# A change to a kernel

A Trainium2 kernel in Tile. Each change is traced through the code before it is run; then its result is given, and at the end why.

## The inputs

From the reference program:

~~~python
D_MODEL = 1024
BATCH = 1
SEQ = 1024
DEPTH = 1
N_MIXERS = 4
QBLOCK = 128
NORM_EPS = 1e-6
NEG_BIG = -1e30
F32 = jnp.float32
DA_HEADS = 8
DA_HEAD_DIM = 64
DA_IN_WIDTH = 3 * DA_HEADS * 2 * DA_HEAD_DIM
NSA_HEADS = 16
NSA_KV_GROUPS = 2
NSA_HEAD_DIM = 64
NSA_QBLOCK = 64
CMP_BLOCK = 32
CMP_STRIDE = 16
CMP_HIDDEN = 256
SEL_BLOCK = 64
N_SELECT = 8
WINDOW = 512
NSA_IN_WIDTH = NSA_HEADS * NSA_HEAD_DIM + 6 * NSA_KV_GROUPS * NSA_HEAD_DIM + 3 * NSA_HEADS
GDN_HEADS = 8
GDN_HEAD_DIM = 128
GDN_CHUNK = 64
GDN_IN_WIDTH = 4 * GDN_HEADS * GDN_HEAD_DIM + 2 * GDN_HEADS
CONV_WIDTH = 4
LRU_WIDTH = D_MODEL
LRU_BLOCKS = 4
LRU_C = 8.0
N_GROUPS = 4
EXPERTS_PER_GROUP = 4
N_EXPERTS = N_GROUPS * EXPERTS_PER_GROUP
TOP_K_IN_GROUP = 2
D_EXPERT = 512
kernel_name = 'hybrid_interleaved_diffattn_nsa_gdn_rglru_hmoe'
~~~

The reference program's inputs, by name, type and shape:

~~~text
x: float32 [1, 1024, 1024]
norm_mix: float32 [1, 1024]
norm_ffn: float32 [1, 1024]
da_w_in: float32 [1, 1024, 3072]
da_q_norm: float32 [1, 64]
da_k_norm: float32 [1, 64]
da_lambda_q1: float32 [1, 64]
da_lambda_k1: float32 [1, 64]
da_lambda_q2: float32 [1, 64]
da_lambda_k2: float32 [1, 64]
da_subln: float32 [1, 128]
da_w_out: float32 [1, 1024, 1024]
nsa_w_in: float32 [0, 1024, 1840]
nsa_q_norm: float32 [0, 64]
nsa_k_norm: float32 [0, 3, 64]
nsa_cmp_pos: float32 [0, 2, 32, 64]
nsa_cmp_w1: float32 [0, 2, 2048, 256]
nsa_cmp_w2: float32 [0, 2, 256, 64]
nsa_w_out: float32 [0, 1024, 1024]
gdn_w_in: float32 [0, 1024, 4112]
gdn_conv_w: float32 [0, 4, 3072]
gdn_a_log: float32 [0, 8]
gdn_dt_bias: float32 [0, 8]
gdn_out_norm: float32 [0, 128]
gdn_w_out: float32 [0, 1024, 1024]
lru_w_in: float32 [0, 1024, 2048]
lru_conv_w: float32 [0, 4, 1024]
lru_conv_b: float32 [0, 1024]
lru_w_a: float32 [0, 4, 256, 256]
lru_b_a: float32 [0, 1024]
lru_w_x: float32 [0, 4, 256, 256]
lru_b_x: float32 [0, 1024]
lru_lambda: float32 [0, 1024]
lru_w_out: float32 [0, 1024, 1024]
moe_w_group: float32 [1, 1024, 4]
moe_b_group: float32 [1, 4]
moe_w_router: float32 [1, 1024, 16]
moe_b_router: float32 [1, 16]
moe_w_gate: float32 [1, 16, 1024, 512]
moe_w_up: float32 [1, 16, 1024, 512]
moe_w_down: float32 [1, 16, 512, 1024]
~~~

## The kernel

This version passes the check below. Parts that the changes do not touch are left out, as marked.

~~~python
from contextlib import ExitStack
import concourse.bass as bass
import concourse.tile as tile
from concourse import mybir
from concourse._compat import with_exitstack
F32 = mybir.dt.float32
F32R = mybir.dt.float32r
BF = mybir.dt.bfloat16
I32 = mybir.dt.int32
AF = mybir.ActivationFunctionType
OP = mybir.AluOpType
AX = mybir.AxisListType
PSUM = bass.MemoryType.PSUM
DRAM = bass.MemoryType.DRAM
T = 1024
D = 1024
H = 8
NT = T // 128
NK = D // 128
LAMBDA_INIT = 0.2
EPS = 1e-6
NE = 16
FE = 512
CAP = 140
REM = CAP - 128
XW = D + NE
RSQRT_MAGIC = 0x5F3759DF
@with_exitstack
def trunk_layer_kernel(ctx, tc, a, out, dbg=None):
    nc = tc.nc
    vec, act, pool, pe, sp = nc.vector, nc.scalar, nc.gpsimd, nc.tensor, nc.sync
    ctx.enter_context(tc.manual_schedule())
    cst = ctx.enter_context(tc.tile_pool(name="cst", bufs=1))
    dram = ctx.enter_context(tc.tile_pool(name="dram", bufs=1, space=DRAM))
    def f(ap):
        return ap.bitcast(F32)
    uid = [0]
    def rsqrt(src, n, pl, tag, eng=None, bufs=2):
        eng = eng or pool
        t = pl.tile([128, 2, n], F32, name="rs_" + tag, bufs=bufs)
        y, u = t[:, 0], t[:, 1]
        eng.tensor_scalar(y.bitcast(I32), src.bitcast(I32), -0.5, float(RSQRT_MAGIC), op0=OP.mult, op1=OP.add)
        for _ in range(3):
            eng.tensor_mul(u, y, y)
            if eng is pool:
                eng.tensor_mul(u, u, src)
                eng.tensor_scalar(u, u, -0.5, 1.5, op0=OP.mult, op1=OP.add)
                eng.tensor_mul(y, y, u)
            else:
                eng.scalar_tensor_tensor(u, u, -0.5, src, op0=OP.mult, op1=OP.mult)
                eng.scalar_tensor_tensor(y, u, 1.5, y, op0=OP.add, op1=OP.mult)
        return y
    ident = cst.tile([128, 128], F32, name="ident")
# ... lines 54 to 56 left out
    o_dram = dram.tile([H - 2, 128, T], F32, name="o_dram")
    xn_dram = dram.tile([T, XW], F32, name="xn_dram")
    xin = a["x"].rearrange("b (t p) d -> (b t) p d", p=128)
    w_in = a["da_w_in"].rearrange("o (c p) (s h e) -> p (o c) s h e", p=128, s=3, h=H)
    big = ctx.enter_context(tc.tile_pool(name="big", bufs=8))
    wp = ctx.enter_context(tc.tile_pool(name="wp", bufs=11))
    def big_tile(shape, dt, name):
        return big.tile(shape, dt, name=name, tag="b8")
    def w_tile(shape, dt, name):
        return wp.tile(shape, dt, name=name, tag="w")
    rt = ctx.enter_context(tc.tile_pool(name="rt", bufs=1))
    wr = rt.tile([128, NK, 20], F32, name="wr")
    b20 = rt.tile([128, 20], F32, name="b20")
    gcol = rt.tile([128, NK], F32, name="gcol")
    ramp = rt.tile([128, 4], F32, name="ramp")
    before = rt.tile([128, 128], BF, name="before")
    ones = rt.tile([128, 128], BF, name="ones")
    slot1 = rt.tile([128, CAP], BF, name="slot1")
    tokp = rt.tile([128, NT, 4], BF, name="tokp")
    dump = rt.tile([128, 2], F32, name="dump")
    rmask = rt.tile([128, 4], F32, name="rmask")
    thr = rt.tile([128, 8], F32, name="thr")
    rank1 = rt.tile([128, NT, NE], F32, name="rank1")
    cnt1 = rt.tile([128, NE], F32, name="cnt1")
    ia = rt.tile([128, NE, 4], F32, name="ia")
    ir = rt.tile([128, 4, 4], F32, name="ir")
    gidx = rt.tile([128, NE + 4], I32, name="gidx")
    sidx = rt.tile([128, NE + 4], I32, name="sidx")
    nround = rt.tile([128, 1], I32, name="nround")
    def routing_constants():
# ... lines 87 to 101 left out
        pool.affine_select(before, ones, pattern=[[1, 128]], compare_op=OP.is_gt, fill=0.0,
                           base=0, channel_multiplier=-1)
        pool.memset(rmask, 1.0)
        pool.affine_select(rmask, rmask, pattern=[[-REM, 4]], compare_op=OP.is_ge, fill=0.0,
                           base=0, channel_multiplier=1)
        pool.affine_select(rmask, rmask, pattern=[[REM, 4]], compare_op=OP.is_ge, fill=0.0,
                           base=REM - 1, channel_multiplier=-1)
        pool.iota(tokp[:, :, 0], pattern=[[1, NT]], base=0, channel_multiplier=0, **imp)
        pool.iota(tokp[:, :, 1], pattern=[[0, NT]], base=0, channel_multiplier=1, **imp)
# ... lines 111 to 113 left out
    def index_masks(t):
        pm = w_tile([128, NE * CAP], BF, "pm")
        def main(e):
            vec.tensor_scalar(pm[:, e * 128:e * 128 + 128], slot1[:, :128], rank1[:, t, e:e + 1], None,
                              op0=OP.is_equal)
        def rem():
            vec.tensor_tensor(pm[:, NE * 128:].rearrange("p (b j s) -> p b j s", b=4, j=4),
                              slot1[:, None, None, 128:].to_broadcast([128, 4, 4, REM]),
                              rank1[:, t].rearrange("p (j b) -> p b j", b=4)[:, :, :, None].to_broadcast([128, 4, 4, REM]),
                              op=OP.is_equal)
        return pm, [lambda: main(order[0]), rem] + [lambda e=e: main(e) for e in order[1:]]
    def index_add(t, pm, ps_pool, tag, first, part=None):
        ps = ps_pool.tile([128, NE + 4, 4], F32, name="ix", tag=tag, bufs=1)
        lo, hi = {None: (0, NE), 0: (0, 1), 1: (1, NE)}[part]
        for e in range(lo, hi):
            pe.matmul(ps[:, e], lhsT=pm[:, e * 128:e * 128 + 128], rhs=tokp[:, t], start=True, stop=True)
        if part != 1:
            for b in range(4):
                m = NE * 128 + b * 4 * REM
                pe.matmul(ps[:4 * REM, NE + b], lhsT=pm[:, m:m + 4 * REM], rhs=tokp[:, t], start=True, stop=True)
        if first:
            vec.tensor_copy(ia, ps[:, :NE])
            vec.tensor_copy(ir[:4 * REM], ps[:4 * REM, NE:])
        else:
            vec.tensor_add(ia[:, lo:hi], ps[:, lo:hi], ia[:, lo:hi])
            if part != 1:
                vec.tensor_add(ir[:4 * REM], ps[:4 * REM, NE:], ir[:4 * REM])
    def gather_index(lo, hi):
        src, p = (ia[:, lo:hi], 128) if hi <= NE else (ir, 4 * REM)
        u = rt.tile([128, NE], F32, name="ixu", bufs=2)[:p, :hi - lo]
        vec.scalar_tensor_tensor(u, src[:p, :, 0], 128.0, src[:p, :, 1], op0=OP.mult, op1=OP.add)
        vec.tensor_copy(gidx[:p, lo:hi], u)
    def scatter_index():
        for p, lo, n, src in ((128, 0, NE, ia), (4 * REM, NE, 4, ir)):
            u = rt.tile([128, 2, NE], F32, name="ixs", bufs=2)
            tok, d = u[:p, 0, :n], u[:p, 1, :n]
            vec.scalar_tensor_tensor(tok, src[:p, :, 0], 128.0, src[:p, :, 1], op0=OP.mult, op1=OP.add)
            vec.tensor_scalar(d, src[:p, :, 2], dump[:p, 1:2], dump[:p, 0:1], op0=OP.mult, op1=OP.add)
            vec.tensor_add(sidx[:p, lo:lo + n], tok, d)
    hT = {}
    es_ps, es_att = ExitStack(), ExitStack()
    if True:
        psS = es_ps.enter_context(tc.tile_pool(name="psS", bufs=2, space=PSUM))
        psQ = es_ps.enter_context(tc.tile_pool(name="psQ", bufs=1, space=PSUM))
        att = es_att.enter_context(tc.tile_pool(name="att", bufs=1))
        bias = att.tile([128, T], F32, name="bias")
# ... lines 160 to 163 left out
        W = {}
        WC = ((0, 3), (3, 6), (6, 8))
        def load_w(h):
            for j, (c0, c1) in enumerate(WC):
                if j < 2:
                    r = w_tile([128, 3, 384], F32, "wraw")
                else:
                    r = att.tile([128, 2, 384], F32, name="wraw2")
                for c in range(c0, c1):
                    sp.dma_start(r[:, c - c0].rearrange("p (s e) -> p s e", s=3), w_in[:, c, :, h, :])
                W["r", h, j] = r
        def split_w(h, c):
            j = c // 3
            if c % 3 == 0:
                W["H", h, j] = w_tile([128, 3, 384], F32R, "wH")
                W["L", h, j] = w_tile([128, 3, 384], F32R, "wL")
            wh, wl, r = W["H", h, j][:, c % 3], W["L", h, j][:, c % 3], W["r", h, j][:, c % 3]
            g = gm[:, c:c + 1]
            act.activation(wh, r, AF.Copy, scale=g)
            vec.scalar_tensor_tensor(wl, r, g, f(wh), op0=OP.mult, op1=OP.subtract)
        xt, RX = {}, {}
        def load_x(t):
            xt[t] = w_tile([128, D], F32, "xraw")
            sp.dma_start(xt[t], xin[t])
        def norm_x(tiles, eng):
            n = len(tiles)
            ss = att.tile([128, 2], F32, name="ssx", bufs=2)[:, :n]
            for i, t in enumerate(tiles):
                sq = att.tile([128, D], F32, name="sqx", tag="pdT", bufs=2)
                act.activation(sq, xt[t], AF.Square, accum_out=ss[:, i:i + 1])
            eng.tensor_scalar(ss, ss, 1.0 / D, EPS, op0=OP.mult, op1=OP.add)
            r = rsqrt(ss, n, att, f"x{n}", eng, 8)
            for i, t in enumerate(tiles):
                RX[t] = r[:, i:i + 1]
        def transpose_x(t):
# ... lines 199 to 201 left out
            if t % 2 and t < 4:
                p8 = psS.tile([128, NK, 128], F32, name="tp8", tag="sc")
            for g in range(2):
                ps = p8[:, 4 * g:4 * g + 4] if t % 2 and t < 4 else psQ.tile([128, 4, 128], F32, name="tp", bufs=2)
# ... lines 206 to 213 left out
        gm8 = att.tile([NK, 128], F32, name="gm8")
        sp.dma_start(gm8, a["norm_mix"].rearrange("o (c p) -> (o c) p", p=128))
        gm = att.tile([128, NK], F32, name="gm")
        gq = att.tile([128, 2], F32, name="gq")
        sub08 = cst.tile([128, 1], F32, name="sub08")
        nlam = cst.tile([128, 1], F32, name="nlam")
        AH, AL, KM, VV = {}, {}, {}, {}
        QK, SS = {}, {}
        LEAD = 4
        def qkv(h, t, part):
            if part == 0:
                if h == 0 and t < LEAD and t % 2:
                    qkv.ps = psQ.tile([128, 384], F32, name="qkv", tag="po", bufs=1)
                elif (8 * h + t >= LEAD and (t - LEAD) % NT in (0, 2)):
                    qkv.ps = psS.tile([128, 384], F32, name="qkv", tag="sc")
                else:
                    qkv.ps = psQ.tile([128, 384], F32, name="qkv", tag="qkv", bufs=1)
            ps = qkv.ps
            for c in range(4 * part, 4 * part + 4):
                for x, w in ((0, "H"), (0, "L"), (1, "H")):
                    pe.matmul(ps, lhsT=hT[t][:, x, c], rhs=W[w, h, c // 3][:, c % 3],
                              start=(c == 0 and x == 0 and w == "H"), stop=(c == 7 and x == 1))
            if part == 1:
                rs = RX[t]
                if t % 2 == 0:
                    QK[h, t // 2] = att.tile([128, 2, 4, 64], F32, name="qk", bufs=2)
                    SS[h, t // 2] = att.tile([128, 2, 4], F32, name="ssq", bufs=2)
                qk = QK[h, t // 2][:, t % 2]
                act.activation(qk.rearrange("p a b -> p (a b)"), ps[:, :256], AF.Copy, scale=rs)
                v = att.tile([128, 2, 128], F32R, name="vHL", bufs=13)
                vb = att.tile([128, 128], BF, name="vb", bufs=13)
# ... lines 245 to 247 left out
                sq = att.tile([128, 4, 64], F32, name="sqk")
# ... lines 249 to 251 left out
        QN = {}
        def qk_norm(h, p):
            ss = SS.pop((h, p)).rearrange("p a b -> p (a b)")
            pool.tensor_scalar(ss, ss, 1.0 / 64, EPS, op0=OP.mult, op1=OP.add)
            rs = rsqrt(ss, 8, att, "qk").rearrange("p (a b) -> p a b", a=2)
            qk = QK.pop((h, p))
            qn = att.tile([128, 2, 4, 2, 64], F32, name="qn")
            QN[h, p] = qn
            for j in range(2):
                pool.tensor_mul(qn[:, j], qk[:, j][:, :, None, :].to_broadcast([128, 4, 2, 64]),
                                rs[:, j][:, :, None, None].to_broadcast([128, 4, 2, 64]))
        def qk_transpose(h, p):
            qn = QN.pop((h, p))
            if p == 0:
                KM[h] = att.tile([128, 2, T], F32R, name="KM")
            ahp = att.tile([128, 2, 2, 128], F32R, name="AH", bufs=2)
            alp = att.tile([128, 2, 2, 128], F32R, name="AL", bufs=2)
            both = []
            for j in range(2):
                ps = psQ.tile([128, 4, 128], F32, name="tp", bufs=2)
# ... lines 272 to 283 left out
        S, SC, PDT, OU, SM = {}, {}, {}, {}, {}
        def scores(h, t):
            w = 128 * (t + 1)
            n = 1 if w <= 512 else 2
            wc = w // n
            st = [att.tile([128, T], F32, name=f"st{c}", bufs=2 - c) for c in range(2)]
            S[h, t] = st[0]
            if h not in SM:
                SM[h] = att.tile([128, NT, 4], F32, name="sm", bufs=2)
            sm = SM[h][:, t]
            nm = att.tile([128, 2], F32, name="nm", bufs=2)
            tiles = []
            for c in range(2):
                if n == 2 or c == 0:
                    p2 = psS.tile([128, 2, 512], F32, name="sc")
                ps = p2 if n == 2 else p2[:, c:c + 1]
                tiles.append(ps)
                for k in range(n):
# ... lines 302 to 305 left out
        def biased(h, t, c):
            st, sm, nm, tiles, n, wc, w = SC[h, t]
            sv = st[c][:, :w].rearrange("p (n w) -> p n w", n=n)
            bv = bias[:, T - w:].rearrange("p (n w) -> p n w", n=n)
            vec.tensor_tensor_reduce(sv, tiles[c][:, :n, :wc], bv, -1.0, 3e38, OP.add, OP.min, nm[:, c:c + 1])
        def expo(h, t, c):
            st, sm, nm, tiles, n, wc, w = SC[h, t]
            act.activation(st[c][:, :w], st[c][:, :w], AF.Exp, scale=-1.0, bias=nm[:, c:c + 1],
                           accum_out=sm[:, c:c + 1])
        def combine(h, t):
            st, sm, nm, tiles, n, wc, w = SC.pop((h, t))
            vec.reciprocal(sm[:, 2:3], sm[:, 1:2])
            vec.scalar_tensor_tensor(sm[:, 3:4], sm[:, 0:1], nlam, sm[:, 2:3], op0=OP.mult, op1=OP.mult)
            vec.scalar_tensor_tensor(st[0][:, :w], st[1][:, :w], sm[:, 3:4], st[0][:, :w],
                                     op0=OP.mult, op1=OP.add)
        def pd_transpose(h, t):
            st = S.pop((h, t))
            ph = att.tile([128, NT, 128], F32R, name="pdH", tag="pdT", bufs=2)
            pl = att.tile([128, NT, 128], BF, name="pdL", bufs=2)
            PDT[h, t] = ph, pl
            for g in range(0, t + 1, 4):
                n = min(4, t + 1 - g)
                ps = psQ.tile([128, 4, 128], F32, name="tp", tag="po" if t < 4 else "tp", bufs=1 if t < 4 else 2)
                for k in range(n):
                    pe.transpose(ps[:, k], st[:, (g + k) * 128:(g + k + 1) * 128], ident)
                act.activation(ph[:, g:g + n], ps[:, :n], AF.Copy)
                vec.tensor_sub(pl[:, g:g + n], ps[:, :n], f(ph[:, g:g + n]))
        def pv(h, t):
            if h not in OU:
                OU[h] = {}, att.tile([128, NT], F32, name="sso", bufs=2)
            ou, sso = OU[h]
            if t % 4 == 0:
                ou[t // 4] = att.tile([128, 4, 128], F32, name="ou", bufs=3)
            ph, pl = PDT.pop((h, t))
            ps = psQ.tile([128, 2, 128], F32, name="po", bufs=1)
# ... lines 341 to 353 left out
            sq = att.tile([128, 128], F32, name="sqo")
            act.activation(sq, o, AF.Square, accum_out=sso[:, t:t + 1])
        ON = {}
        def o_norm(h):
            ou, sso = OU[h]
            sm = SM.pop(h)
            e = att.tile([128, 2, NT], F32, name="epso")
            pool.tensor_mul(e[:, 0], sm[:, :, 0], sm[:, :, 0])
            pool.tensor_scalar(e[:, 0], e[:, 0], EPS, None, op0=OP.mult)
            pool.tensor_scalar(e[:, 1], sso, 1.0 / 128, None, op0=OP.mult)
            pool.tensor_add(e[:, 0], e[:, 0], e[:, 1])
            r = rsqrt(e[:, 0], NT, att, "o")
            for g in range(2):
                pool.tensor_mul(ou[g], ou[g], r[:, 4 * g:4 * g + 4, None].to_broadcast([128, 4, 128]))
        def o_transpose(h):
            ou, sso = OU.pop(h)
            oT = att.tile([128, T], F32, name="oT")
            for g in range(2):
                ps = psQ.tile([128, 4, 128], F32, name="tp", bufs=2)
                for k in range(4):
                    pe.transpose(ps[:, k], ou[g][:, k], ident)
                act.activation(oT[:, 512 * g:512 * g + 512], ps.rearrange("p a b -> p (a b)"), AF.Copy,
                               scale=sub08)
            ON[h] = oT
            if h < H - 2:
                sp.dma_start(o_dram[h], oT)
# ... lines 380 to 382 left out
        def load_gain():
            R["gain"] = w_tile([128, D], F32, "gffn")
            g = a["norm_ffn"]
            sp.dma_start(R["gain"], bass.AP(tensor=g.tensor, offset=g.offset, ap=[[0, 128], [1, D]]))
        def load_wout(k):
            wo["r", k] = w_tile([128, 2, 512], F32, "woraw")
            c, d = 2 * (k % 4), 512 * (k // 4)
            sp.dma_start(wo["r", k], w_out[:, c:c + 2, d:d + 512])
        def split_wout(k):
            wo[k] = big_tile([128, 2, 2, 512], F32R, "wo")
            r = wo.pop(("r", k))
            act.activation(wo[k][:, 0], r, AF.Copy)
            vec.tensor_sub(wo[k][:, 1], r, f(wo[k][:, 0]))
        def load_o(t):
            ORAW[t] = att.tile([128, H - 2, 128], F32, name="oraw")
            sp.dma_start(ORAW[t], o_view[:, :H - 2, t * 128:(t + 1) * 128])
        def load_res(t):
            xr[t] = w_tile([128, D], F32, "xres")
            sp.dma_start(xr[t], xin[t])
        def prep_o(t):
            oh = w_tile([128, H, 128], F32R, "oH")
            r = ORAW.pop(t)
            ol = w_tile([128, H, 128], F32R, "oL")
            for dst, src in ((slice(0, H - 2), r), (slice(H - 2, H - 1), ON[H - 2][:, None, t * 128:(t + 1) * 128])):
                act.activation(oh[:, dst], src, AF.Copy)
                vec.tensor_sub(ol[:, dst], src, f(oh[:, dst]))
            ot[t] = oh, ol
        def o_norm1(t):
            ou, sso = OU[H - 1]
            s0 = SM[H - 1][:, t, 0:1]
            e = att.tile([128, 2], F32, name="eps1", bufs=2)
            pool.tensor_mul(e[:, 0:1], s0, s0)
            pool.tensor_scalar(e[:, 0:1], e[:, 0:1], EPS, None, op0=OP.mult)
            pool.tensor_scalar(e[:, 1:2], sso[:, t:t + 1], 1.0 / 128, None, op0=OP.mult)
            pool.tensor_add(e[:, 0:1], e[:, 0:1], e[:, 1:2])
            r = rsqrt(e[:, 0:1], 1, att, "o1")
            o = ou[t // 4][:, t % 4]
            pool.tensor_scalar(o, o, r, None, op0=OP.mult)
        def o_transpose1(t):
            ou, sso = OU[H - 1]
            oh, ol = ot[t]
            ps = psQ.tile([128, 4, 128], F32, name="tp", bufs=2)
            pe.transpose(ps[:, 0], ou[t // 4][:, t % 4], ident)
            act.activation(oh[:, H - 1], ps[:, 0], AF.Copy, scale=sub08)
            vec.scalar_tensor_tensor(ol[:, H - 1], ps[:, 0], sub08, f(oh[:, H - 1]),
                                     op0=OP.mult, op1=OP.subtract)
        def out_proj(t, half, c0=0, c1=NK):
            if c0 == 0:
                if t < 4 or half == 0:
                    out_proj.ps = psQ.tile([128, 512], F32, name="op", tag="qkv", bufs=1)
                else:
                    out_proj.ps = psS.tile([128, 512], F32, name="op", tag="sc")
            ps = out_proj.ps
            oh, ol = ot[t]
            hs = slice(512 * half, 512 * half + 512)
            for c in range(c0, c1):
                for o, w in ((oh, 0), (oh, 1), (ol, 0)):
                    pe.matmul(ps, lhsT=o[:, c], rhs=wo[4 * half + c // 2][:, w, c % 2],
                              start=(c == 0 and o is oh and w == 0), stop=(c == NK - 1 and o is ol))
            if c1 == NK:
                vec.tensor_add(xr[t][:, hs], ps, xr[t][:, hs])
        R = {}
        def square(t, half=None):
            if t not in R:
                R[t] = w_tile([128, XW], F32, "xn"), rt.tile([128, 2], F32, name="ss2", bufs=2)
            xn, ss = R[t]
            cs, k = (slice(0, D), 0) if half is None else (slice(512 * half, 512 * half + 512), half)
            junk = xn[:, cs] if half is None else R["T", t][0][:, 4:].rearrange("p a b -> p (a b)")
            act.activation(junk, xr[t][:, cs], AF.Square, accum_out=ss[:, k:k + 1])
        def residual(t):
            ot.pop(t)
            x2 = xr[t]
            sp.dma_start(out[t * 128:(t + 1) * 128], x2)
            if t == NT - 1:
                sp.dma_start(out[T:], x2)
                return
            square(t)
            xn, ss = R[t]
            pool.tensor_scalar(ss[:, 0:1], ss[:, 0:1], 1.0 / D, EPS, op0=OP.mult, op1=OP.add)
            R[t] = xn, rsqrt(ss[:, 0:1], 1, rt, "x2")
        def times_gain(t, x, q):
            pool.tensor_mul(R[t][0][:, :D].rearrange("p (c q) -> p c q", q=128)[:, :, q], x[:, :, q],
                            R["gain"].rearrange("p (q c) -> p c q", c=NK)[:, :, q])
        def route_x(t, halves=(0, 1)):
            if 0 in halves:
                if t < 5:
                    xT = att.tile([128, NK, 128], F32, name="x2T", tag="pdT", bufs=2)
                else:
                    xT = w_tile([128, NK, 128], F32, "x2T")
                R["T", t] = xT, psS.tile([128, NK, 128], F32, name="tp8", tag="sc")
            xT, ps = R["T", t]
            for k in range(4 * halves[0], 4 * halves[-1] + 4):
                pe.transpose(ps[:, k], xr[t][:, k * 128:(k + 1) * 128], ident)
            for g in halves:
                act.activation(xT[:, 4 * g:4 * g + 4], ps[:, 4 * g:4 * g + 4], AF.Copy)
        def logits(t, c0=0, c1=NK):
            if c0 == 0:
                R["l", t] = psQ.tile([128, 32], F32, name="lg", tag="tp", bufs=2)
            for c in range(c0, c1):
                pe.matmul(R["l", t][:, :20], lhsT=R["T", t][0][:, c], rhs=wr[:, c], start=(c == 0), stop=(c == NK - 1))
        fill = []
        class Interleaved:
            def __getattr__(self, name):
                def call(*args, **kw):
                    r = getattr(nc.vector, name)(*args, **kw)
                    if fill:
                        fill.pop(0)()
                    return r
                return call
        def flush():
            while fill:
                fill.pop(0)()
        def route(t):
            if t >= 0:
                logits(t)
                route_b(t)
            flush()
        iv = Interleaved()
        def first_of(eq, name):
            w = rt.tile([128, 5], F32, name=name, bufs=2)
            iv.tensor_tensor_reduce(w[:, :4], eq, ramp, 1.0, 0.0, OP.mult, OP.max, w[:, 4:5])
            iv.tensor_scalar(w[:, :4], w[:, :4], w[:, 4:5], None, op0=OP.is_equal)
            return w[:, :4]
        def route_b(t):
# ... lines 507 to 509 left out
            lg = rt.tile([128, 20], F32, name="lg", bufs=2)
            iv.scalar_tensor_tensor(lg, ps[:, :20], rs, b20, op0=OP.mult, op1=OP.add)
            if t < NT - 1:
                act.activation(xn[:, :D].rearrange("p (c q) -> p q c", q=128), x2.rearrange("p (q c) -> p q c", c=NK),
                               AF.Copy, scale=rs)
                times_gain(t, xn[:, :D].rearrange("p (c q) -> p c q", q=128), slice(0, 128))
            else:
                act.activation(xn[:, :D], xn[:, :D], AF.Copy, scale=rs)
                sp.dma_start(xn_dram[t * 128:(t + 1) * 128, :D], xn[:, :D])
            l16 = lg[:, 4:].rearrange("p (g e) -> p g e", g=4)
            s = rt.tile([128, 8], F32, name="rs", bufs=2)
            e4 = rt.tile([128, 4], F32, name="e4", bufs=2)
            eq = rt.tile([128, 4], F32, name="eq", bufs=2)
            m = rt.tile([128, 4, 4], F32, name="mx4", bufs=2)
            k = rt.tile([128, 4, 4, 4], F32, name="k16", bufs=2)
            o1, o2, l2, c = (k[:, i] for i in range(4))
            sel = rt.tile([128, 4, 4], BF, name="sel", bufs=2)
            rampb = ramp[:, None, :].to_broadcast([128, 4, 4])
            def wide(x):
                return x[:, :, None].to_broadcast([128, 4, 4])
# ... lines 530 to 543 left out
            iv.tensor_tensor_reduce(e4, og, m[:, 3], 1.0, 0.0, OP.mult, OP.add, s[:, 3:4])
            iv.tensor_reduce(m[:, 1], o2, axis=AX.X, op=OP.max)
            act.activation(s[:, 4:5], s[:, 3:4], AF.Exp)
            iv.reciprocal(s[:, 2:3], s[:, 1:2])
            iv.tensor_tensor(o2, o2, wide(m[:, 1]), op=OP.is_equal)
            iv.tensor_scalar(s[:, 5:6], s[:, 4:5], 1.0, None, op0=OP.add)
            iv.tensor_add(c, o1, o2)
            iv.reciprocal(s[:, 5:6], s[:, 5:6])
            iv.tensor_mul(sel, c, wide(og))
            iv.tensor_mul(s[:, 5:6], s[:, 5:6], s[:, 2:3])
            iv.tensor_mul(s[:, 6:7], s[:, 5:6], s[:, 4:5])
            iv.tensor_scalar(c, o1, s[:, 5:6], None, op0=OP.mult)
            iv.scalar_tensor_tensor(c, o2, s[:, 6:7], c, op0=OP.mult, op1=OP.add)
            iv.tensor_mul(xn[:, D:].rearrange("p (g e) -> p g e", g=4), c, wide(og))
            if t < NT - 1:
                sp.dma_start(xn_dram[t * 128:(t + 1) * 128], xn)
            else:
                sp.dma_start(xn_dram[t * 128:(t + 1) * 128, D:], xn[:, D:])
            R[t] = sel.rearrange("p g e -> p (g e)")
        def route_r(t):
            sv = R.pop(t)
            ps = psQ.tile([128, 32], F32, name="rk", tag="tp", bufs=2)
            pe.matmul(ps[:, :16], lhsT=before, rhs=sv, start=True, stop=True)
            pe.matmul(ps[:, 16:], lhsT=ones, rhs=sv, start=True, stop=True)
            r = rt.tile([128, NE], F32, name="rk1", bufs=2)
            vec.tensor_add(r, ps[:, :16], cnt1)
            vec.tensor_mul(rank1[:, t], r, sv)
            vec.tensor_add(cnt1, ps[:, 16:], cnt1)
            R["pm", t], todo = index_masks(t)
            fill.extend(todo)
        def route_i(t, part=None, tag="po"):
            index_add(t, R["pm", t], psQ, tag, t == 0, part)
        def load_params():
            load_params.lqk = lqk = w_tile([128, 4, 64], F32, "lqk")
            with nc.allow_non_contiguous_dma(reason="small vectors"):
                for i, n in enumerate(("da_lambda_q1", "da_lambda_k1", "da_lambda_q2", "da_lambda_k2")):
                    sp.dma_start(lqk[:, i], bass.AP(tensor=a[n].tensor, offset=a[n].offset, ap=[[0, 128], [1, 64]]))
                for i, n in enumerate(("da_q_norm", "da_k_norm")):
                    for s in range(2):
                        sp.dma_start(gq[64 * s:64 * s + 64, i:i + 1], a[n].rearrange("o d -> d o"))
                sp.dma_start(sub08, a["da_subln"].rearrange("o d -> d o"))
        def lambda_and_gains():
            ld = att.tile([128, 2], F32, name="ld")
            lqk = load_params.lqk
            lj = w_tile([128, 64], F32, "lj")
            for i in range(2):
                vec.tensor_tensor_reduce(lj, lqk[:, 2 * i], lqk[:, 2 * i + 1], 1.0, 0.0, OP.mult, OP.add, ld[:, i:i + 1])
            act.activation(ld, ld, AF.Exp)
            vec.scalar_tensor_tensor(nlam, ld[:, 1:2], -LAMBDA_INIT, ld[:, 0:1], op0=OP.add, op1=OP.subtract)
            vec.scalar_tensor_tensor(gq[:, 0:1], gq[:, 0:1], 0.125, gq[:, 1:2], op0=OP.mult, op1=OP.mult)
            vec.tensor_scalar(sub08, sub08, 1.0 - LAMBDA_INIT, None, op0=OP.mult)
        load_x(0)
        load_w(0)
        load_x(1)
        load_x(2)
        load_x(3)
        load_x(4)
        ps = psQ.tile([128, 4, 128], F32, name="tp", bufs=2)
        pe.transpose(ps[:, 0, :NK], gm8, ident[:NK, :NK])
        vec.tensor_copy(gm, ps[:, 0, :NK])
        transpose_x(0)
        for c in range(NK):
            split_w(0, c)
        norm_x([0], pool)
        def on(f_, g, *args):
            if 0 <= g < NT * H:
                f_(g // NT, g % NT, *args)
        def on1(f_, t, *args):
            if 0 <= t < NT:
                f_(t, *args)
        E0, LATE = NT * H - LEAD, 5
        def more_tokens(q):
            if q + 2 < NT:
                transpose_x(q + 2)
                for tiles in {0: [(2, 3)], 1: [(4, 5)], 3: [(6, 7)]}.get(q, ()):
                    norm_x(tiles, pool)
                if q + 5 < NT:
                    load_x(q + 5)
        def crossings(g, h, t):
            if g % 2 and 0 <= g + 1 < NT * H:
                qk_transpose((g + 1) // NT, (g + 1) % NT // 2)
            if t == (4 if h < H - 1 else 3) and 0 < h < H:
                o_transpose(h - 1)
        for g in range(-LEAD, E0 + LATE):
            h, t = divmod(g, NT)
            q = g + LEAD
            e = g - E0
            if t == 0 and 0 <= h < H:
                vec.tensor_scalar(bias, bias, 0.5, None, op0=OP.mult)
            on(scores, g)
            on(biased, g, 0)
            if g > 2:
                crossings(g, h, t)
            on(expo, g, 0)
            on(biased, g, 1)
            if e >= 0:
                on1(out_proj, e, 0)
            on(qkv, q, 0)
            on(pd_transpose, g - 1)
            on(expo, g, 1)
            on(combine, g)
            if 0 <= h < H - 1:
                if h == 0:
                    chunks = {0: (0, 1), 1: (2,), 2: (3, 4), 3: (5, 6, 7)}.get(t, ())
                else:
                    chunks = {0: (3,), 1: (4,), 2: (5,), 3: (6, 7)}.get(t, ())
                for c in chunks:
                    split_w(h + 1, c)
            if t >= 5 and 0 <= h < H - 2:
                split_w(h + 2, t - 5)
            if 0 < e + NT < NT:
                c = e + NT - 1
                split_wout(c)
                if c + 4 < NK:
                    load_wout(c + 4)
            if e == -1:
                prep_o(0)
            if e >= 0:
                on1(route_x, e - 1)
                on1(route_i, e - 3)
                on1(route_r, e - 2)
                on1(prep_o, e + 1)
                on1(o_transpose1, e + 1)
                on1(load_o, e + 2)
                on1(load_res, e + 1)
                on1(out_proj, e, 1)
                route(e - 1)
                on1(residual, e)
            if q == 0:
                transpose_x(1)
                norm_x([1], pool)
            if g <= 2:
                crossings(g, h, t)
            on(qkv, q, 1)
            on(pv, g - 1)
            if q == 0:
                more_tokens(q)
            if q % 2 and q < NT * H:
                qk_norm(q // NT, q % NT // 2)
            if t == (1 if h < H - 1 else 0) and 0 < h < H:
                o_norm(h - 1)
            if q > 0:
                more_tokens(q)
            if g == -LEAD:
                load_params()
            if g == -LEAD + 1:
                lambda_and_gains()
                load_w(1)
            if e == -2:
                load_o(0)
            if g == 9:
                routing_constants()
            if t == 3 and 0 <= h < H - 2:
                load_w(h + 2)
            if g == E0 - NT - 1:
                load_gain()
                for c in range(4):
                    load_wout(c)
            if e == -1:
                split_wout(NK - 1)
                o_transpose1(0)
                load_o(1)
                load_res(0)
            on1(o_norm1, g - 1 - NT * (H - 1))
        def late(e):
            out_proj(e, 0, 0, 4)
            route_x(e - 1)
            route_i(e - 3)
            route_r(e - 2)
            flush()
            if e == LATE:
                prep_o(e + 1)
                o_transpose1(e + 1)
                load_o(e + 2)
            if e + 1 < NT:
                load_res(e + 1)
            out_proj(e, 0, 4, NK)
            route(e - 1)
            out_proj(e, 1)
            residual(e)
        def last(start):
            t = NT - 1
            out_proj(t, 0, 0, 4)
            route_x(t - 1)
            route_i(t - 3)
            route_r(t - 2)
            flush()
            out_proj(t, 0, 4, NK)
            start(0)
            route(t - 1)
            start(1)
            out_proj(t, 1, 0, 4)
            route_x(t, (0,))
            square(t, 0)
            xn, ss = R[t]
            pool.tensor_scalar(ss[:, 0:1], ss[:, 0:1], 1.0 / D, EPS, op0=OP.mult, op1=OP.add)
            x2 = xr[t].rearrange("p (q c) -> p c q", c=NK)
            times_gain(t, x2, slice(0, 64))
            start(2)
            route_i(t - 2)
            out_proj(t, 1, 4, NK)
            square(t, 1)
            logits(t, 0, 4)
            route_x(t, (1,))
            logits(t, 4)
            residual(t)
            times_gain(t, x2, slice(64, 128))
            route_r(t - 1)
            iv.scalar_tensor_tensor(ss[:, 1:2], ss[:, 1:2], 1.0 / D, ss[:, 0:1], op0=OP.mult, op1=OP.add)
            R[t] = xn, rsqrt(ss[:, 1:2], 1, rt, "x2", iv)
            start(3)
            route_b(t)
            start(4)
            flush()
            route_i(t - 1)
            route_r(t)
            fill.pop(0)()
            fill.pop(0)()
            route_i(t, 0)
            gather_index(0, 1)
            gather_index(NE, NE + 4)
            start(5)
            flush()
            route_i(t, 1, "qkv")
            gather_index(1, NE)
            scatter_index()
            es_ps.close()
        late(LATE)
        prep_o(LATE + 2)
        o_transpose1(LATE + 2)
        es_att.close()
    wg = a["moe_w_gate"].rearrange("o e (p c) f -> p (o e) c f", p=128)
    wu = a["moe_w_up"].rearrange("o e (p c) f -> p (o e) c f", p=128)
    wd = a["moe_w_down"].rearrange("o e (c p) d -> p (o e) c d", p=128)
    def moe_round(index):
        with ExitStack() as es:
            mo = es.enter_context(tc.tile_pool(name="mo", bufs=1))
            tiles = [(0, 0), (0, 1)]
            for n in range(NE - 1):
                tiles += [(n, 2), (n, 3), (n + 1, 0), (n + 1, 1), (n, 4), (n, 5)]
            tiles[-2:-2] = [(NE - 1, 2), (NE - 1, 3)]
            tiles += [(NE - 1, 4), (NE - 1, 5)]
            LA, NR = 4, 5
            raw, WH, WL, X, Y, HX, XR, YR = {}, {}, {}, {}, {}, {}, {}, {}
            def load(g):
                if g >= len(tiles):
                    return
                n, k = tiles[g]
                e = order[n]
                r = mo.tile([128, 4, 512], F32, name="raw", bufs=5)
                raw[g] = r
                if k < 4:
                    sp.dma_start(r, (wg, wu)[k // 2][:, e, 4 * (k % 2):4 * (k % 2) + 4])
                else:
                    sp.dma_start(r, wd[:, e, :, 512 * (k - 4):512 * (k - 4) + 512])
            def split_h(g):
                if g < len(tiles):
                    WH[g] = big_tile([128, 4, 512], F32R, "mH")
                    act.activation(WH[g], raw[g], AF.Copy)
            def split_l(g):
                if g < len(tiles):
                    for i, eng in enumerate((pool, vec)):
                        split_half(g, i, eng)
            def split_half(g, i, eng):
                if i == 0:
                    WL[g] = mo.tile([128, 4, 512], BF, name="mL", bufs=4)
                cs = slice(2 * i, 2 * i + 2)
                eng.tensor_sub(WL[g][:, cs], raw[g][:, cs], f(WH[g])[:, cs])
            def ahead(g):
                split_h(g + LA + 1)
                split_l(g + LA)
                load(g + LA + 4)
            def gather(n):
                e = order[n]
                x = w_tile([128, XW], F32, "xg")
                pool.indirect_dma_start(out=x, out_offset=None, in_=xn_dram[:, :],
                                        in_offset=bass.IndirectOffsetOnAxis(ap=gidx[:, e:e + 1], axis=0))
                X["g", n] = x
            def gather_rem(b):
                x = w_tile([128, XW], F32, "xgr")
                pool.indirect_dma_start(out=x[:4 * REM], out_offset=None, in_=xn_dram[:, :],
                                        in_offset=bass.IndirectOffsetOnAxis(ap=gidx[:4 * REM, NE + b:NE + b + 1], axis=0))
                X["gr", b] = x
            def xpose_rem(b):
                x = X["gr", b]
                p = ps.tile([128, NK, 4 * REM], F32, name="tp", bufs=2)
                for c in range(NK):
                    pe.transpose(p[:, c], x[:4 * REM, c * 128:(c + 1) * 128], ident[:4 * REM, :4 * REM])
                xr = mo.tile([128, NK, 4 * REM], F32, name="xr")
                act.activation(xr, p, AF.Copy)
                cr = mo.tile([128, 5], F32, name="cr", bufs=2)
                vec.tensor_tensor_reduce(cr[:4 * REM, :4], x[:4 * REM, D + b::4], rmask[:4 * REM], 1.0, 0.0,
                                         OP.mult, OP.add, cr[:4 * REM, 4:5])
                XR[b] = xr, cr
            def xpose(n):
                x = X["g", n]
                xT = mo.tile([128, NK, 2, CAP], F32R, name="xT", bufs=2)
                xb = mo.tile([128, NK, CAP], BF, name="xb", bufs=2)
                tp = []
                for g in range(2):
                    tp.append(ps.tile([128, 4, 128], F32, name="tp", bufs=2))
                    for k in range(4):
                        c = 4 * g + k
                        pe.transpose(tp[g][:, k], x[:, c * 128:(c + 1) * 128], ident)
                def rest():
                    for g in range(2):
                        gs = slice(4 * g, 4 * g + 4)
                        act.activation(xT[:, gs, 0, :128], tp[g], AF.Copy)
                        vec.tensor_sub(xT[:, gs, 1, :128], tp[g], f(xT[:, gs, 0, :128]))
                    b, j = divmod(n, 4)
                    r = XR[b][0][:, :, REM * j:REM * j + REM]
                    act.activation(xT[:, :, 0, 128:], r, AF.Copy)
                    vec.tensor_sub(xT[:, :, 1, 128:], r, f(xT[:, :, 0, 128:]))
                    vec.tensor_copy(xb, f(xT[:, :, 0]))
                    X["T", n] = xT, xb
                return rest
            def products(g, res, rhs, rb, c0, nc_):
                wh, wl = WH.pop(g), WL.pop(g)
                def high(i, c):
                    pe.matmul(res[i // 2][:, i % 2, :2 * CAP], lhsT=wh[:, c - c0, 128 * i:128 * i + 128],
                              rhs=rhs[:, c].rearrange("p a b -> p (a b)"),
                              start=(c == 0), stop=(c == nc_ - 1), skip_group_check=True)
                def low(i, c):
                    pe.matmul(res[i // 2][:, i % 2, :CAP], lhsT=wl[:, c - c0, 128 * i:128 * i + 128], rhs=rb[:, c],
                              start=False, stop=False, skip_group_check=True)
                for j in range(0, 4, 2):
                    for i in range(j, j + 2):
                        for c in range(c0, c0 + 3):
                            high(i, c)
                    for i in range(j, j + 2):
                        for c in range(c0, c0 + 4):
                            low(i, c)
                    for i in range(j, j + 2):
                        high(i, c0 + 3)
            def results():
                return [ps.tile([128, 2, 512], F32, name="gu", bufs=3) for _ in range(2)]
            def sums(res):
                return [p[:, :, :2 * CAP].rearrange("p i (h n) -> p i n h", h=2) for p in res]
            pos, done_h, done_l = [0], [LA + 1], [LA]
            def prepare(g):
                lead = LA - (g >= 48)
                r = (g - 2) % 6
                while done_l[0] <= g + lead + [0, 0, 0, 0, 0, 0][r]:
                    if done_h[0] <= done_l[0]:
                        split_h(done_h[0])
                        done_h[0] += 1
                    split_l(done_l[0])
                    load(done_l[0] + NR)
                    done_l[0] += 1
                while done_h[0] <= g + lead + 1 + [0, 0, 0, 0, 0, -1][r]:
                    split_h(done_h[0])
                    done_h[0] += 1
            def half(res, rhs, rb, c0, nc_, behind=None):
                g = pos[0]
                pos[0] += 1
                products(g, res, rhs, rb, c0, nc_)
                if behind:
                    behind()
                prepare(g)
            GT = {}
            def gate(n):
                def silu():
                    GT[n] = []
                    for p in sums(res):
                        gt = mo.tile([128, 2, CAP], F32, name="gt", bufs=2)
                        vec.tensor_reduce(gt, p, axis=AX.X, op=OP.add)
                        act.activation(gt, gt, AF.Silu)
                        GT[n].append(gt)
                xT, xb = X["T", n]
                res = results()
                half(res, xT, xb, 0, NK)
                half(res, xT, xb, 4, NK, silu)
            def up(n, first, second):
                def hidden():
                    if b:
                        b()
                    HX[n] = hx, hb = w_tile([128, 4, 2, CAP], F32R, "hx"), mo.tile([128, 4, CAP], BF, name="hb", bufs=2)
                    for i, p in enumerate(sums(res)):
                        ut = mo.tile([128, 2, CAP], F32, name="ut", bufs=2)
                        qs = slice(2 * i, 2 * i + 2)
                        vec.tensor_reduce(ut, p, axis=AX.X, op=OP.add)
                        vec.tensor_mul(ut, GT[n][i], ut)
                        act.activation(hx[:, qs, 0], ut, AF.Copy)
                        vec.tensor_sub(hx[:, qs, 1], ut, f(hx[:, qs, 0]))
                        vec.tensor_copy(hb[:, qs], f(hx[:, qs, 0]))
                xT, xb = X["T", n]
                res = results()
                a_ = first() if first else None
                half(res, xT, xb, 0, NK, a_)
                b = second() if second else None
                half(res, xT, xb, 4, NK, hidden)
            def down(n, q, first=None):
                def out_():
                    if a_:
                        a_()
                    for i, p in enumerate(sums(res)):
                        vec.tensor_reduce(Y[n][:, 4 * q + 2 * i:4 * q + 2 * i + 2], p, axis=AX.X, op=OP.add)
                if q == 0:
                    Y[n] = w_tile([128, NK, CAP], F32, "yT")
                res = results()
                a_ = first() if first else None
                half(res, *HX[n], 0, 4, out_)
            def finish(n):
                b, j = divmod(n, 4)
                y = Y.pop(n)
                if j == 0:
                    YR[b] = mo.tile([128, NK, 4, REM], F32, name="yr", bufs=2)
                pool.tensor_copy(YR[b][:, :, j], y[:, :, 128:])
                return add(lambda c: y[:, c, :128], 128, order[n], X["g", n][:, D + order[n]:D + order[n] + 1])
            def finish_rem(b):
                yr = YR.pop(b)
                return add(lambda c: yr[:, c].rearrange("p a b -> p (a b)"), 4 * REM, NE + b, XR[b][1][:4 * REM, 4:5])
            def add(part, m, col, cw):
                tp = []
                for g in range(2):
                    tp.append(ps.tile([128, 4, 128], F32, name="tp", bufs=2))
                    for k in range(4):
                        pe.transpose(tp[g][:m, k], part(4 * g + k), ident)
                def rest():
                    yo = w_tile([128, D], F32, "yo")
                    for g in range(2):
                        act.activation(yo[:m, 512 * g:512 * g + 512], tp[g][:m].rearrange("p a b -> p (a b)"), AF.Copy,
                                       scale=cw)
                    pool.indirect_dma_start(out=out[:, :], out_offset=bass.IndirectOffsetOnAxis(ap=sidx[:m, col:col + 1], axis=0),
                                            in_=yo[:m], in_offset=None, compute_op=OP.add)
                return rest
            def start(part):
                if part == 0:
                    split_h(0)
                elif part == 1:
                    split_half(0, 0, pool)
                    split_half(0, 1, pool)
                    load(0 + NR)
                    split_h(1)
                elif part == 2:
                    split_h(2)
                elif part == 3:
                    split_half(1, 0, pool)
                    split_half(1, 1, pool)
                    load(1 + NR)
                    split_h(3)
                    split_h(4)
                    split_half(2, 0, pool)
                elif part == 4:
                    split_half(2, 1, pool)
                    load(2 + NR)
                else:
                    gather(0)
                    gather_rem(0)
            for g in range(NR):
                load(g)
            index(start)
            split_l(3)
            load(3 + NR)
            gather(1)
            ps = es.enter_context(tc.tile_pool(name="psm", bufs=1, space=PSUM))
            xpose_rem(0)
            xpose(0)()
            for g in range(4, LA):
                split_l(g)
                load(g + NR)
                split_h(g + 1)
            def after(n):
                if n % 4 == 1 and n > 1:
                    finish_rem(n // 4 - 1)()
                if n % 4 == 2 and n + 2 < NE:
                    xpose_rem(n // 4 + 1)
            gate(0)
            for n in range(NE - 1):
                up(n, lambda: xpose(n + 1), (lambda: finish(n - 1)) if n else None)
                if n + 2 < NE:
                    gather(n + 2)
                    if n % 4 == 1 and n + 3 < NE:
                        gather_rem((n + 3) // 4)
                gate(n + 1)
                if n == NE - 2:
                    up(NE - 1, None, None)
                down(n, 0)
                after(n)
                down(n, 1)
            n = NE - 1
            down(n, 0, lambda: finish(n - 1))
            down(n, 1)
            finish(n)()
            finish_rem(n // 4)()
    def general_rounds():
        mx = rt.tile([128, 10], F32, name="mx")
        vec.tensor_reduce(mx[:, 0:1], cnt1, axis=AX.X, op=OP.max)
        vec.tensor_scalar(mx[:, 1:9], thr, 1.0, mx[:, 0:1], op0=OP.add, op1=OP.is_lt)
        vec.tensor_reduce(mx[:, 9:10], mx[:, 1:9], axis=AX.X, op=OP.add)
        vec.tensor_copy(nround, mx[:, 9:10])
        n = nc.values_load(nround[0:1, 0:1], min_val=0, max_val=8)
        with tc.For_i(0, n):
            vec.tensor_scalar(rank1, rank1, -float(CAP), None, op0=OP.add)
            moe_round(next_index)
    def next_index(start):
        with tc.tile_pool(name="psi", bufs=1, space=PSUM) as psi:
            for t in range(NT):
                pm, todo = index_masks(t)
                for do in todo:
                    do()
                index_add(t, pm, psi, "ix", t == 0)
        gather_index(0, NE)
        gather_index(NE, NE + 4)
        scatter_index()
        for part in range(6):
            start(part)
    def first_index(start):
        for e in range(LATE + 1, NT - 1):
            late(e)
        last(start)
    moe_round(first_index)
    general_rounds()
_INS = ["x", "norm_mix", "norm_ffn", "da_w_in", "da_q_norm", "da_k_norm", "da_lambda_q1", "da_lambda_k1",
        "da_lambda_q2", "da_lambda_k2", "da_subln", "da_w_out", "moe_w_group", "moe_b_group", "moe_w_router",
        "moe_b_router", "moe_w_gate", "moe_w_up", "moe_w_down"]
def kernel(**inputs):
    import numpy as _np
    import concourse.bacc as _bacc
    from concourse.bass_utils import run_bass_kernel_spmd as _run
    nc = _bacc.Bacc("TRN2", target_bir_lowering=False, num_devices=1)
    arrays, aps = {}, {}
    for name in _INS:
        v = _np.ascontiguousarray(inputs[name])
        arrays[f"in_{name}_dram"] = v
        aps[name] = nc.dram_tensor(f"in_{name}_dram", v.shape, mybir.dt.from_np(v.dtype), kind="ExternalInput").ap()
    out = nc.dram_tensor("out_0_dram", (T + 128, D), F32, kind="ExternalOutput").ap()
    with tile.TileContext(nc) as tc:
        trunk_layer_kernel(tc, aps, out)
    r = _run(nc, [arrays], core_ids=[0])
    return r.results[0]["out_0_dram"][:T].reshape(1, T, D)
~~~

## The check

Each version is built for the chip and then run in the instruction-level simulator with its race detector on. The run must end, and the outputs must be finite and agree with the reference within bounds. A version can fail by a data race, a semaphore race, a deadlock, NaN or inf, wrong values, a read of memory that it has not written, or a refusal by the build. The simulator fills memory that was never written with NaN and refuses most reads of bytes that still belong to an earlier tile. Tile gives a tile its slot at its first write; tiles of one tag take their slots in the order in which the code first writes them, while other ready work may be reordered; a deadlock over slots is found when the kernel is built.

## Change 1, to the kernel above

~~~diff
--- before.py
+++ after.py
@@ -739,8 +739,8 @@
             pool.tensor_scalar(ss[:, 0:1], ss[:, 0:1], 1.0 / D, EPS, op0=OP.mult, op1=OP.add)
             x2 = xr[t].rearrange("p (q c) -> p c q", c=NK)
             times_gain(t, x2, slice(0, 64))
+            route_i(t - 2)
             start(2)
-            route_i(t - 2)
             out_proj(t, 1, 4, NK)
             square(t, 1)
             logits(t, 0, 4)
@@ -826,7 +826,10 @@
                 X["gr", b] = x
             def xpose_rem(b):
                 x = X["gr", b]
-                p = ps.tile([128, NK, 4 * REM], F32, name="tp", bufs=2)
+                if b == 0:
+                    p = ps.tile([128, NK, 4 * REM], F32, name="tp0", tag="gu", bufs=3)
+                else:
+                    p = ps.tile([128, NK, 4 * REM], F32, name="tp", bufs=2)
                 for c in range(NK):
                     pe.transpose(p[:, c], x[:4 * REM, c * 128:(c + 1) * 128], ident[:4 * REM, :4 * REM])
                 xr = mo.tile([128, NK, 4 * REM], F32, name="xr")
@@ -972,24 +975,23 @@
                     split_h(0)
                 elif part == 1:
                     split_half(0, 0, pool)
-                    split_half(0, 1, pool)
+                elif part == 2:
+                    split_half(0, 1, vec)
                     load(0 + NR)
-                    split_h(1)
-                elif part == 2:
-                    split_h(2)
                 elif part == 3:
+                    for g in range(1, 4):
+                        split_h(g)
                     split_half(1, 0, pool)
                     split_half(1, 1, pool)
+                elif part == 4:
                     load(1 + NR)
-                    split_h(3)
                     split_h(4)
                     split_half(2, 0, pool)
-                elif part == 4:
                     split_half(2, 1, pool)
-                    load(2 + NR)
                 else:
                     gather(0)
                     gather_rem(0)
+                    load(2 + NR)
             for g in range(NR):
                 load(g)
             index(start)
@@ -997,8 +999,9 @@
             load(3 + NR)
             gather(1)
             ps = es.enter_context(tc.tile_pool(name="psm", bufs=1, space=PSUM))
+            rest = xpose(0)
             xpose_rem(0)
-            xpose(0)()
+            rest()
             for g in range(4, LA):
                 split_l(g)
                 load(g + NR)
~~~

### Trace

1. The hunks, in order.
   - `last`: `route_i(t - 2)` moves ahead of `start(2)`. It touches PSUM tag "po", `ia`, `ir` and the `pm` of token tile 5.
   - `xpose_rem`: for b == 0 the PSUM tile becomes "tp0" on tag "gu", bufs=3. Other b keep tag "tp", bufs=2.
   - `start`: the `split_h`, `split_half` and `load` calls move among parts 1 to 5, and `split_half(0, 1)` goes from pool to vec. Tags "raw" (5 slots), "mL" (4) and "b8" (8) are touched.
   - After `index(start)`: `xpose(0)` is called before `xpose_rem(0)`, and its returned closure afterwards.

2. Does the moved `route_i(5)` read anything not yet produced? It needs `R["pm", 5]`, built by `route_r(t - 2)` earlier in `last`, whose masks are emitted by the `flush()` right after it. The old `start(2)` held only `split_h(2)`, which writes neither `pm`, `ia` nor a psQ tile. On PE, `route_i(5)` stays between `out_proj(t, 1, 0, 4)` with the half-0 transposes and `out_proj(t, 1, 4, NK)`. The single "po" slot was last read by the vector adds of `route_i(4)`, already emitted. The move changes no producer order.

3. Tally of `start` after the change, for parts 0 to 5.
   - Part 0: H0.
   - Part 1: L0 first half.
   - Part 2: L0 second half, load 5.
   - Part 3: H1, H2, H3, both halves of L1.
   - Part 4: load 6, H4, both halves of L2.
   - Part 5: gather(0), gather_rem(0), load 7.

   After it come `split_l(3)` and `load(3 + NR)` = load 8. So H0..H4, L0..L3 and loads 0..8 each occur once. `done_h = [LA + 1]` is 5 and `done_l = [LA]` is 4, so `prepare` continues at H5, L4 and load 9. No index is lost or doubled.

4. Does each low half read a high tile that already exists? L0 reads `WH[0]` from part 0. L1 reads `WH[1]`, created just above it in part 3. L2 reads `WH[2]` from part 3, one part earlier. L3 reads `WH[3]`, also from part 3. `WL[0]` is made only when `i == 0`, in part 1, before part 2 uses `i == 1`. The Python names resolve, and the loop variable `g` inside `start` is local to it.

5. The vector form of `split_half(0, 1, vec)` writes `WL[0][:, 2:4]` while pool writes `WL[0][:, 0:2]`. These ranges are disjoint. The operands are fp32 SBUF reads of 128 partitions and a bf16 SBUF write. Both inputs start at partition 0, so the mixed-quadrant VectorE hazard described in the Trainium skill's "VectorE: DVE Perf Modes" has no A instruction here. The PE reader, `low`, takes all of `WL[0]` and waits on both engines through the tile's dependencies.

6. Can the "raw" ring of 5 deadlock? Load 5 takes the slot of raw 0. Its readers are H0 (part 0), pool (part 1) and vec (part 2), all emitted before the load. Load 6 needs raw 1 free: H1 and both L1 halves are in part 3, before part 4. Load 7 needs raw 2 free: H2 is in part 3 and L2 is at the end of part 4, before part 5. Load 8 needs raw 3 free: H3, then `split_l(3)`, precede it. Each wait points back in the code.

7. SP queue: load 5 sits ahead of `residual(t)` and the `xn_dram` stores of `route_b(7)`. It waits for the vector op in part 2, which now follows the vector adds of `route_i(5)`. Those adds wait only on PE matmuls emitted before them, and those matmuls need the masks already flushed. None of them needs a later SP transfer. Load 6 now comes after the `route_b` stores, which removes a wait in front of them. No cycle appears on SP.

8. "b8" has 8 slots, all held by `wo[0..7]`, 8192 bytes each, the same size as an mH tile. H0..H3 take over `wo[0..3]`, last read by `out_proj(t, 0, 4, NK)`, which precedes `start(0)`. H4 takes over `wo[4]`, last read in `out_proj(t, 1, 0, 4)`, well before part 4. The ACT queue therefore waits on PE work already issued. The first-write order H0, H1, H2, H3, H4 is monotone.

9. "mL" has 4 slots and takes L0, L1, L2, L3 in that order, so no reuse precedes the first products. Pool in part 3 waits for ACT's H1, emitted just before. ACT in `route_b(7)` follows H3 on its queue, and H1..H3 need only loads 1 to 3, queued before `index(start)`, beside the slots of step 8. Neither engine waits on a later instruction of the other.

10. The general round: `next_index` runs all six parts in sequence after its masks and `scatter_index()`. The per-ring argument of steps 6 to 9 does not depend on the work between parts, so it holds there too. `gidx` is written before part 5 reads it.

11. PSUM space and slot size: "tp" is 2 x 2048 bytes, two banks. "gu" is 3 x 4096 bytes, six banks. That makes eight banks. "tp0" is 8 x 48 x 4 = 1536 bytes, in one bank of a "gu" slot sized to the largest tile of its tag. Each `p[:, c]` is 192 bytes inside that bank, so no transpose output crosses a bank.

12. Does calling `xpose(0)` first block on "tp"? It first-writes two "tp" tiles, filling both slots, and their only readers are in `rest`. `xpose_rem(0)` comes next and would need a third "tp" slot, but its b == 0 branch takes "gu" slot 0, which is free. Then `rest()` reads both "tp" tiles and `XR[0]`, which `xpose_rem(0)` has just set. The calls for b = 1..3 come from `after(n)` on tag "tp", at places where the previous `xpose` pair has been read by its closure. That question closes.

13. Ring of "gu": tp0 is the first tile, read by `act.activation(xr, p, AF.Copy)` before `gate(0)`. `gate(0)` takes two more slots. `up(0)` takes the third slot, free after that copy, and then one whose reader is `silu`, run as `behind` inside `gate(0)`. The next `results()` likewise finds its readers already emitted. The phase shifts by one tile with no forward wait.

14. Stale written-bits: the tp0 transposes may leave bits set in a "gu" bank. The Trainium skill's "PSUM — Partial Sum Buffer" says a `first_mm` matmul clears the bits of the whole 2 KiB bank over the quadrants it writes. Each `res[i // 2][:, i % 2]` is exactly one bank, and `high(i, 0)` with `start=(c == 0)` precedes every `low(i, c)`. Old bits cannot add into a sum. Columns above 280 are not read by `sums`.

15. Data of the first transposes: `x` for `xpose(0)` comes from `gather(0)` and for `xpose_rem(0)` from `gather_rem(0)`, both in part 5. Only 48 rows of the latter are read, `x[:4 * REM]`, exactly the rows gathered. Allocation order on tag "w" is unchanged. Opening `psm` after `es_ps.close()` is also unchanged, and tp0's banks are covered by the same pool-reuse dependencies as the other psm tiles.

16. Weighing. The left-out lines of `route_b`, `rsqrt` and others do not touch the moved buffers as far as the printed calls show. The riskiest new access is the third PSUM tile between `xpose(0)` and its closure; `name="tp0", tag="gu", bufs=3` closes it, with the `start=(c == 0)` of `high` covering the bits. Next is load 5 behind a vector op, closed by all readers of raw 0 being emitted first. No fault was found, so the forecast is that the version passes.

Verdict before the run: it passes the check (chance of passing: 92 in 100).

### Result

The version passed the check.

## Why change 1 passed

A near version deadlocked:

~~~text
DeadlockException: Deadlock detected!
Tile tp_8911 (needed by I-8912, InstMatmult from kernel.py::831) is waiting for a slot of tag 'tp' (without tag= or offset=, a tile's tag is its name) of pool 'psm' (bufs=2); all of that tag's slots are held by tp_8901, tp_8906.
Tile mL_8965 (needed by I-8966, InstTensorTensor from kernel.py::811) is waiting for a slot of tag 'mL' (without tag= or offset=, a tile's tag is its name) of pool 'mo' (bufs=4); all of that tag's slots are held by mL_8607, mL_8728, mL_8782, mL_8887.
[cut]
~~~

From that version to this one:

~~~diff
--- before.py
+++ after.py
@@ -827,5 +827,8 @@
             def xpose_rem(b):
                 x = X["gr", b]
-                p = ps.tile([128, NK, 4 * REM], F32, name="tp", bufs=2)
+                if b == 0:
+                    p = ps.tile([128, NK, 4 * REM], F32, name="tp0", tag="gu", bufs=3)
+                else:
+                    p = ps.tile([128, NK, 4 * REM], F32, name="tp", bufs=2)
                 for c in range(NK):
                     pe.transpose(p[:, c], x[:4 * REM, c * 128:(c + 1) * 128], ident[:4 * REM, :4 * REM])
~~~

The new order is `rest = xpose(0)`, `xpose_rem(0)`, `rest()`. `xpose(0)` first-writes two "tp" tiles, which fills `bufs=2`. Their only readers are the ACT copies and vector subtractions inside `rest()`, issued after `xpose_rem(0)`. A third "tp" tile in `xpose_rem(0)` would therefore wait for readers behind it: PE stops at the transpose, and ACT stops at `act.activation(xr, p, AF.Copy)`, ahead of the copies that would free a slot.

The line that prevents this is `p = ps.tile([128, NK, 4 * REM], F32, name="tp0", tag="gu", bufs=3)`. "gu" is empty then, and the tile's 1536 bytes fit one bank of its 4096-byte slot. The ACT copy releases it, before `up(0)` needs that slot again.

The near version lacks only this branch. Its message says tp_8911, needed by InstMatmult I-8912, waits while tp_8901 and tp_8906 hold both slots. These are likely the pair of `xpose(0)`. The second wait, mL_8965, is likely a consequence: the holders mL_8607, mL_8728, mL_8782 and mL_8887 are the four low halves, and the products that read them stand behind the blocked transpose on PE.

The deciding rule is slot by first write and release by the last reader, with each engine held to the written order by `tc.manual_schedule()`; the first half comes from the task's statement, and the message shows both slots still held. The build found the cycle, so nothing reached a chip.

The trace in hindsight. Step 12 decided it: it counted two "tp" tiles held open, saw the need for a third, and closed it with the "gu" branch. Step 13 closed the knock-on count in the "gu" ring.

Step 10 is false in "does not depend on the work between parts": step 7 argues from `route_i(5)` and `route_b`, and step 8 from `out_proj` reading `wo`. In a general round the "b8" holders are the previous round's mH tiles, read by its `products`; the conclusion stands on that. Step 16 is also wrong to count `rsqrt` among the left-out lines: it is printed whole, and nothing rests on the slip.

The pass settles, for the simulator, the doubts on the moved loads and the written bits. How a chip behaves was not run.

To carry over. Where `tc.manual_schedule()` fixes the engines' order and a producer is split from the closure that reads its PSUM tiles, with another user placed between them, count that tag's live tiles against `bufs`, and check that the slot the middle user needs is not freed only by an instruction that waits behind it.
